# A change to a kernel

A Trainium2 kernel in raw Bass. Each change is traced through the code before it is run; then its result is given, and at the end why.

## The inputs

From the reference program:

~~~python
D_MODEL = 1024
BATCH = 1
SEQ = 512
DEPTH = 1
CHUNK = 64
Q_BLOCK = 128
PLE_DIM = 256
EPS = 1e-6
NEG_INF = -1e30
MLA_HEADS = 8
MLA_Q_RANK = 256
MLA_KV_RANK = 128
MLA_NOPE = 64
MLA_ROPE = 32
MLA_QK = MLA_NOPE + MLA_ROPE
MLA_V = 64
ROPE_THETA = 10000.0
DIFF_HEADS = 4
DIFF_QK = 64
DIFF_V = 2 * DIFF_QK
MIX_WIDTH = MLA_HEADS * MLA_V + DIFF_HEADS * DIFF_V
NUM_BUCKETS = 32
MAX_DISTANCE = 1024
D_FF = 2816
CONV_WIDTH = 3
OFF_Q_LAT = 0
OFF_KV_LAT = OFF_Q_LAT + MLA_Q_RANK
OFF_K_ROPE = OFF_KV_LAT + MLA_KV_RANK
OFF_DIFF_Q = OFF_K_ROPE + MLA_ROPE
OFF_DIFF_K = OFF_DIFF_Q + DIFF_HEADS * 2 * DIFF_QK
OFF_DIFF_V = OFF_DIFF_K + DIFF_HEADS * 2 * DIFF_QK
IN_COLS = OFF_DIFF_V + DIFF_HEADS * DIFF_V
ATT_HEADS = 8
ATT_HEAD_DIM = 128
KV_LATENT = 256
IDX_HEADS = 8
IDX_DIM = 64
TOPK_MAX = 256
ATT_SCALE = ATT_HEAD_DIM ** -0.5
INDEX_SCALE = (IDX_HEADS ** -0.5) * (IDX_DIM ** -0.5)
DN_HEADS = 8
DN_DK = 128
DN_DV = 128
CONV_WIDTH_2 = 4
N_GROUPS = 4
EXPERT_TOPK = 2
def setup_inputs(seed=0):
    out = dict(first_inputs(seed))
    for name, value in second_inputs(seed + 1).items():
        if name != "x":
            out[name + "_2"] = value
    return out
def setup_inputs(seed=0):
    import zlib
    import numpy as np
    out = dict(_drawn_inputs(seed))
    spreads = {}
    factors = {'q_lat_norm_g': 4.518,
     'kv_lat_norm_g': 3.022,
     'mla_q_norm_g': 3.865,
     'mla_k_norm_g': 3.995,
     'lambda_q2': 7.09,
     'conv_b': 4.727,
     'ple_norm_g': 2.765,
     'b_ada_2': 3.912,
     'kv_norm_g_2': 22.82,
     'dn_norm_g_2': 22.091}
    for name, (base, spread) in spreads.items():
        noise = np.random.default_rng([zlib.crc32(name.encode()), seed]).standard_normal(out[name].shape)
        drawn = base * np.exp(spread * noise) if base else spread * noise
        out[name] = jnp.asarray(drawn.astype(out[name].dtype))
    for name, factor in factors.items():
        out[name] = (out[name] * factor).astype(out[name].dtype)
    return out
~~~

## The kernel

This version passes the check below. Parts that the changes do not touch are left out, as marked.

~~~python
import math
from collections import Counter
from contextlib import ExitStack
import numpy as np
import concourse.bass as bass
from concourse import mybir
ALU = mybir.AluOpType
ACT = mybir.ActivationFunctionType
AX = mybir.AxisListType
F32 = mybir.dt.float32
I32 = mybir.dt.int32
P = 128
SEQ, D = 512, 1024
NT, KD = SEQ // P, D // P
# ... lines 15 to 28 left out
CONV2 = 4
GROUPS, PER_GROUP = 4, 8
EXPERTS, EFF = 32, 512
OFF_QATT = 0
OFF_CKV = 1024
OFF_QIDX = OFF_CKV + KV_LAT
OFF_KIDX = OFF_QIDX + IDX_H * IDX_D
OFF_WIDX = OFF_KIDX + IDX_D
OFF_QKV = OFF_WIDX + IDX_H
OFF_AB = OFF_QKV + 3 * 1024
OFF_Z = OFF_AB + 16
OFF_GATE = OFF_Z + 1024
N_IN2 = OFF_GATE + 2048
# ... lines 42 to 55 stand in the diff
        out[name] = (at, n)
        at += n
    return out, at
CONSTS, N_CONST = layout([
    ("ident", 128),
    ("upper", 128), ("upper_strict", 128), ("lower", 128), ("ones", 128), ("iota", 128),
    ("token", NT), ("block_start", BLOCKS + 1), ("key_bias", EXPERTS),
    ("cos", NT * 16), ("sin", NT * 16), ("chunk_mask", 512), ("causal_mask", 512),
    ("level0", 128), ("level0_t", 128), ("levels_t", 6 * 128)])
COLS, N_COLS = layout([
    ("attn_norm_g", KD), ("ffn_norm_g", KD), ("ple_norm_g", KD), ("q_lat_norm_g", 2),
    ("kv_lat_norm_g", 1), ("kv_norm_g_2", 2), ("c_2", KD), ("conv_b", FT), ("b_ada_2", 48),
    ("conv_w", CONV1 * FT), ("conv_w_2", CONV2 * 24)])
# ... lines 69 to 72 left out
def shape_constants():
    c = np.zeros((P, N_CONST), np.float32)
    def put(name, v):
        a, n = CONSTS[name]
        c[:, a:a + n] = np.asarray(v, np.float32).reshape(P, n)
    i, j = np.arange(P)[:, None], np.arange(P)[None, :]
    put("ident", i == j)
    freq = (np.float32(10000.0) ** (-np.arange(16, dtype=np.float32) / np.float32(16))).astype(np.float32)
    ang = np.arange(SEQ, dtype=np.float32)[:, None] * freq
    put("cos", np.cos(ang).reshape(NT, P, 16).transpose(1, 0, 2))
    put("sin", np.sin(ang).reshape(NT, P, 16).transpose(1, 0, 2))
    diag = np.zeros((P, 512), np.float32)
    diag[:, 384:] = np.where(j // CHUNK <= i // CHUNK, 0.0, NEG)
    put("chunk_mask", diag)
    diag[:, 384:] = np.where(j <= i, 0.0, NEG)
    put("causal_mask", diag)
    put("upper", i <= j)
    put("upper_strict", i < j)
    put("lower", i >= j)
    put("ones", np.ones((P, P)))
    put("iota", np.broadcast_to(j, (P, P)))
# ... lines 94 to 101 stand in the diff
    put("level0", level(0))
    put("level0_t", level(0).T)
    put("levels_t", np.concatenate([level(n).T for n in range(1, 7)], axis=1))
    rel = np.arange(640) - 511
    half, exact = BUCKETS // 2, BUCKETS // 4
    n = np.abs(rel)
    big = exact + (np.log(np.maximum(n, 1).astype(np.float32) / np.float32(exact))
                   / np.float32(math.log(MAX_DISTANCE / exact)) * np.float32(half - exact)).astype(np.int32)
    bucket = (rel > 0) * half + np.where(n < exact, n, np.minimum(big, half - 1))
    one_hot = (bucket[None, :] == np.arange(BUCKETS)[:, None]).astype(np.float32)
    return c, one_hot
def build(nc, t, out):
    SC1 = [nc.dram_tensor("relative_bias_lines", (P, DIFF_H, 640), F32, kind="Internal").ap(),
           nc.dram_tensor("x_rows", (SEQ, D), F32, kind="Internal").ap(),
           nc.dram_tensor("expert_rows", (2 * SEQ, D), F32, kind="Internal").ap()]
    bias_line, x_rows, y_rows = SC1
    with ExitStack() as ctx:
        def sem(name):
            return ctx.enter_context(nc.semaphore(name))
        FREE_FLOATS = 53096
        mem = ctx.enter_context(nc.sbuf_tensor("mem", [P, FREE_FLOATS], F32))
        top = [0]
        def place(at, *dims):
            n = int(np.prod(dims))
            assert at + n <= FREE_FLOATS, (at, dims)
            v = mem[:, at:at + n]
            if len(dims) == 2:
                v = v.rearrange("p (a b) -> p a b", a=dims[0])
            if len(dims) == 3:
                v = v.rearrange("p (a b c) -> p a b c", a=dims[0], b=dims[1])
            return v
        def keep(*dims):
            at = top[0]
            top[0] += int(np.prod(dims))
            return place(at, *dims)
# ... lines 137 to 139 left out
        gate_rows = keep(2, D)
# ... lines 141 to 143 left out
        x = keep(NT, D)
        work = top[0]
# ... lines 146 to 149 left out
        def column(name, k=None):
            a, n = COLS[name]
            return col[:, a:a + n] if k is None else col[:, a + k:a + k + 1]
# ... lines 153 to 157 left out
        def tiny(n):
            a = cut["tiny"]
            cut["tiny"] += n
            assert cut["tiny"] <= 640
# ... lines 162 to 179 left out
        SLOT, SLOTS = 4096, 3
        ring = work
        hT = place(ring + SLOTS * SLOT, KD, SEQ)
        A0 = ring + (SLOTS + 1) * SLOT
        def areas(parts):
            at, o = A0, {}
            for name, dims in parts:
                o[name] = place(at, *dims)
                at += int(np.prod(dims))
            assert at <= FREE_FLOATS, (at, FREE_FLOATS)
# ... lines 190 to 194 left out
        heads = place(pT_at, 2, 768)
        square = place(pT_at + 1536, 1024)
        latT = place(pT_at + 2560, 3, SEQ)
        rope_t = S1["s"][:, 0, :].rearrange("p (a b c) -> p a b c", a=4, b=8)
        xn = S1["pT"].rearrange("p a b c -> p (a b c)")[:, 0:2 * D].rearrange("p (a b) -> p a b", a=2)
# ... lines 200 to 204 left out
        staging = place(ring + SLOTS * SLOT, 3, P)
        cond_b = place(A0 + 24192, KD, P)
        flat_s = S1["s"].rearrange("p a b -> p (a b)")
        one_hot, rel_table = flat_s[:, 512:1152], flat_s[:, 1152:1156]
        rel_wide = flat_s[:, 1156:1668].rearrange("p (a b) -> p a b", a=4)
        bias_head = S1["yT"].rearrange("p a b -> p (a b)")[:, 0:4 * 640].rearrange("p (a b) -> p a b", a=4)
        S2 = areas([("act", (FT, SEQ)), ("conv", (2, SEQ)),
                    ("sig", (2, SEQ)), ("tmp", (SEQ,)), ("p", (NT, PLE)), ("pleT", (2, SEQ)), ("xn", (2, D))])
        S3 = areas([("qT", (8, SEQ)), ("q_idx", (4, SEQ)), ("k_idx", (SEQ,)), ("small", (NT, 344)),
                    ("kvT", (2, SEQ)), ("kT", (8, SEQ)), ("v", (NT, D)), ("sel", (3, SEQ)),
                    ("score", (SEQ,)), ("s", (3, SEQ)), ("pT", (1, NT, SEQ))])
        S4 = areas([("yT", (8, SEQ)), ("dnT", (8, SEQ)), ("q", (HG, SEQ)), ("k", (HG, SEQ)), ("v", (HG, SEQ)),
                    ("z", (NT, HG * DH))]
                   + [(n, (HG, P)) for n in ("tmp", "decay", "A", "AT", "qk", "qkT", "k_tail", "k_bg", "v_b",
                                             "X", "XT", "L0", "L1", "u", "wT", "state")]
# ... lines 220 to 227 stand in the diff
            a = at[0]
            at[0] += int(np.prod(dims))
            return place(a, *dims)
        def wide_at(i):
            return place(PLACE_AT[i], KD, EFF)
        def down_at(i):
            return place(PLACE_AT[i], EFF // P, D)
        xg = moe(D)
        xgT = moe(2, KD, P)
        hb = moe(EFF)
# ... lines 238 to 245 stand in the diff
        choice = [moe(NT, 32), moe(NT, 32)]
        rank = moe(NT, 32)
        n_of_e, key, place_of, row_of, past, spare_n, spare_end, jump = (moe(32) for _ in range(8))
        dest_all = moe(2 * NT)
        dest = [dest_all[:, 0:NT], dest_all[:, NT:2 * NT]]
        count, place_in = moe(2 * NT), moe(2 * NT)
        gate_of = [moe(NT), moe(NT)]
        token_key = moe(2, NT)
        r_m1, r_m2, r_t = moe(NT), moe(NT), moe(NT)
        rev = moe(8)
        order_f = moe(EXPERTS + SPARE)
        w_route = place(M0 + 3 * D, KD, 36)
        flat_T = xgT.rearrange("p a b c -> p (a b c)")
        ge = flat_T[:, 0:2 * NT * (BLOCKS + 1)].rearrange("p (a b) -> p a b", a=2 * NT)
        in_block = flat_T[:, 512:512 + 2 * NT * BLOCKS].rearrange("p (a b) -> p a b", a=2 * NT)
        both, wide = (flat_T[:, a:a + NT * 32].rearrange("p (a b) -> p a b", a=NT) for a in (768, 896))
        slot_row, slot_past = flat_T[:, 1024:1024 + BLOCKS], flat_T[:, 1088:1088 + BLOCKS]
        slot_hot = xg.rearrange("p (a b) -> p a b", a=2 * NT)
        pairs_of = place(M0 + 3 * D, EXPERTS, EXPERTS)
        assert BLOCKS == EXPERTS
        ints = ctx.enter_context(nc.sbuf_tensor("ints", [P, 3 * BLOCKS + SPARE + 1], I32))
        slot_token = ints[:, 0:BLOCKS]
        order_i = ints[:, BLOCKS:2 * BLOCKS + SPARE]
        slot_to = ints[:, 2 * BLOCKS + SPARE:3 * BLOCKS + SPARE]
        spare_i = ints[:, 3 * BLOCKS + SPARE:3 * BLOCKS + SPARE + 1]
        banks = [ctx.enter_context(nc.psum_tensor(f"bank{i}", [P, 512], F32)) for i in range(8)]
        dve_full, dve_free = sem("dve_ring_full"), sem("dve_ring_free")
        act_full, act_free = sem("act_ring_full"), sem("act_ring_free")
        loaded = sem("inputs_loaded")
        x_loaded = sem("x_loaded")
        p_loaded = sem("p_loaded")
        ln_loaded = sem("ln_rows_loaded")
        ln2_loaded = sem("ln_rows_2_loaded")
        route_loaded = sem("route_weights_loaded")
        w_full = [sem(f"weights_in_slot{i}") for i in range(SLOTS)]
        w_free = sem("weights_used_early")
        dve_step, act_step, pool_step = sem("dve_step"), sem("act_step"), sem("pool_step")
        var_ready, std_ready = sem("variance_ready"), sem("deviation_ready")
        tp_ready = sem("rows_to_transpose_ready")
        s_ready, e_ready, p_ready = sem("scores_masked"), sem("scores_exp"), sem("probabilities_ready")
        silu_in, silu_out = sem("conv_ready"), sem("silu_ready")
        sig_out, sig_used = sem("gates_ready"), sem("gates_used")
        to_act, from_act = sem("dve_to_act"), sem("act_to_dve")
        to_pe = sem("dve_to_pe")
        to_pool, from_pool = sem("dve_to_pool"), sem("pool_to_pe")
        line_out, bias_in = sem("bias_line_written"), sem("bias_loaded")
        x_spilled = sem("x_rows_written")
        expand_loaded = sem("expansion_weights_loaded")
        items = []
        def w3(ap):
            return ap.rearrange("(k p) n -> p k n", p=P)
        def item(name, *loads):
            items.append((name, loads))
        def slot_view(n, k, width, extra=0):
            return place(ring + (n % SLOTS) * SLOT + extra, k, width)
        def add(name, src, k, width):
            n = len(items)
            item(name, (slot_view(n, k, width), w3(src)))
        W = {k: v[0] if len(v.shape) > 2 or k.startswith("w_") else v for k, v in t.items()}
# ... lines 305 to 312 left out
        for a, n in ff_chunks:
            add("gate", W["w_gate"][:, a:a + n], KD, n)
            add("up", W["w_up"][:, a:a + n], KD, n)
        down_parts = [(0, 8), (8, 8), (16, 6)]
        for c in range(2):
            for k0, nk in down_parts:
                add("down", W["w_down"][k0 * P:(k0 + nk) * P, c * 512:(c + 1) * 512], nk, 512)
        add("ple_proj", W["w_ple_proj"], 2, D)
# ... lines 321 to 323 left out
        n = len(items)
# ... lines 325 to 331 left out
        n = len(items)
# ... lines 333 to 341 left out
        for c in range(2):
            for name, src in (("gate_a", wi2[:, OFF_GATE + c * 512:OFF_GATE + (c + 1) * 512]),
                              ("br_a", W["w_br_att_2"][:, c * 512:(c + 1) * 512]),
                              ("gate_d", wi2[:, OFF_GATE + D + c * 512:OFF_GATE + D + (c + 1) * 512]),
                              ("br_d", W["w_br_dn_2"][:, c * 512:(c + 1) * 512])):
                add(name, src, KD, 512)
# ... lines 348 to 350 left out
        for n, (_, loads) in enumerate(items):
            slot_total[n % SLOTS] += 16 * len(loads)
            slot_need.append(slot_total[n % SLOTS])
        item_done = []
        mark = {}
        units = [(h, q) for h in range(8) for q in range(NT)]
        diff_units = [(h, q) for h in range(DIFF_H) for q in range(NT)]
        def spare_blocks(eng):
            return eng.value_load(spare_i[0:1, 0:1], min_val=0, max_val=SPARE)
        def members(b):
            if b < SINGLES:
                return (b,)
# ... lines 363 to 375 stand in the diff
        mod_written, mod_back = sem("modulation_written"), sem("modulation_by_row")
        place_full = [sem(f"expert_weights_in_place{i}") for i in range(PLACES)]
        gate_full, up_full, silu_done, hb_ready = (sem(n) for n in ("gate_full", "up_full", "silu_done", "hidden"))
        ht_full, ht_taken, y_full = sem("hidden_turned"), sem("hidden_turned_taken"), sem("y_full")
        y0_taken, y1_taken = sem("y_left_taken"), sem("y_right_taken")
        y_stored = [sem(f"y_stored{i}") for i in range(2)]
        y_back = [sem(f"y_gathered{q}") for q in range(NT)]
        x_done, out_stored = sem("x_done"), sem("out_stored")
        tables_ready, experts_known = sem("tables_ready"), sem("experts_known")
        def flat(v):
            return v.rearrange("p a b -> p (a b)")
        def inner_at(v, n):
            return v.to_broadcast([P, v.shape[1], n])
        flat_y = S1["yT"].rearrange("p a b -> p (a b)")
        wq = flat_y[:, 0:1536].rearrange("p (a b) -> p a b", a=2)
# ... lines 391 to 395 left out
        for name, (a, n) in COLS.items():
            k = 0
            src = t[name]
            src = src.rearrange("a b n -> (a b n)") if len(src.shape) == 3 else src.rearrange("a n -> (a n)")
            src = src.rearrange("(r p) -> r p", p=P)
            while k < n:
                g, r = divmod(a + k, P)
                m = min(n - k, P - r)
                first_loads.append((staging[r:r + m, g, :], src[k:k + m, :]))
                k += m
        for name, (a, n) in ROWS.items():
            first_loads.append((rows(name), spread(name, n)))
        for j in range(2):
            first_loads.append((gate_rows[:, j, :], spread("b_ada_2", D, (2 + 3 * j) * D)))
# ... lines 410 to 413 left out
        def _(pe):
# ... lines 415 to 422 left out
            def full(last, ring_name):
                done[ring_name] += 1
                last.then_inc(dve_full if ring_name == "dve" else act_full, 1)
            def taken(ring_name):
                pe.wait_ge(dve_free if ring_name == "dve" else act_free, done[ring_name])
            def weights(name):
                n = nxt["item"]
                assert items[n][0] == name, (items[n][0], name)
                pe.wait_ge(w_full[n % SLOTS], slot_need[n])
                nxt["item"] += 1
                return [v for v, _ in items[n][1]]
            def used(ring_name=None):
                item_done.append((dve_full, done["dve"]) if ring_name == "dve" else (act_full, done["act"]))
# ... lines 436 to 438 left out
            def product(o, pairs):
                for i, (l, r) in enumerate(pairs):
# ... lines 441 to 452 left out
            def turn(ring_name, sources, width=P):
                b = bank(ring_name)
                for i, s in enumerate(sources):
                    last = pe.transpose(b[0:width, i * P:(i + 1) * P], s, ident)
                full(last, ring_name)
            def turn_x(from_xn):
                for q in range(NT):
                    if from_xn:
                        to_wait(tp_ready)
                        src = xnb[:, q % 2, :]
                    else:
                        src = x[:, q, :]
                    for hf in range(2):
                        turn("dve", [src[:, (4 * hf + k) * P:(4 * hf + k + 1) * P] for k in range(4)])
# ... lines 467 to 505 left out
            def head_turns(G, width):
# ... lines 507 to 509 left out
                src = heads[:, u % 2, 0:G * width].rearrange("p (g d) -> p g d", g=G)
                per = 4
                for a in range(0, G, per):
                    turn("act", [src[:, a + i, :] for i in range(per)], width)
                mark["heads", u] = done["act"]
# ... lines 515 to 532 left out
            def attention(name, qT, kT, K, v_of, out_of, pT, beside=None):
# ... lines 534 to 539 left out
                def turns(n):
                    h, q = units[n]
                    to_wait(p_ready)
                    src = sbuf[:, n % 3, :]
                    turn("act", [src[:, k * P:(k + 1) * P] for k in range(q + 1)])
                    mark[name, "T", n] = done["act"]
                def values(h):
                    b = bank("dve")
                    pe.wait_ge(act_free, mark[name, "T", 4 * h + 3])
# ... lines 549 to 553 left out
                    mark[name, "PV", h] = done["dve"]
# ... lines 555 to 571 left out
            for q in range(NT):
                head_turns2 = head_turns
                for _ in range(2):
# ... lines 575 to 578 left out
                    mark["heads", u] = done["act"]
# ... lines 580 to 588 left out
            def diff_turns(n):
# ... lines 590 to 592 left out
                mark["diff", "T", n] = done["act"]
            def diff_values(n):
                h, q = diff_units[n]
                b = bank("dve")
                pe.wait_ge(act_free, mark["diff", "T", n])
                full(product(b[:, 0:P], [(S1["pT"][:, n % 2, k, 0:P], S1["dv"][:, k, h * P:(h + 1) * P])
                                         for k in range(q + 1)]), "dve")
                mark["diff", "PV", n] = done["dve"]
# ... lines 601 to 616 left out
            mark["attention added"] = done["dve"]
            xnb = S2["xn"]
            turn_x(True)
            for a, n in ff_chunks:
                for name in ("gate", "up"):
# ... lines 622 to 624 left out
            for c in range(2):
                open_banks = []
                for i, (k0, nk) in enumerate(down_parts):
                    w = weights("down")[0]
                    for q in range(NT):
                        if i == 0:
                            n = done["dve"] + q
                            pe.wait_ge(dve_free, n - 3)
                            open_banks.append(banks[n % 4])
# ... lines 634 to 637 left out
                        if i == 2:
                            last.then_inc(dve_full, 1)
                    if i < 2:
                        last.then_inc(w_free, 1)
                        nxt["wfree"] += 1
                        item_done.append((w_free, nxt["wfree"]))
# ... lines 644 to 651 left out
            item_done.append(None)
            at_item = len(item_done) - 1
# ... lines 654 to 663 left out
            item_done[at_item] = (dve_full, done["dve"])
# ... lines 665 to 712 left out
            for g in range(2):
# ... lines 714 to 726 left out
                B = S4
                def some(ring_name, heads_, lhs, rhs):
                    b = bank(ring_name)
                    for i, h in enumerate(heads_):
# ... lines 731 to 739 left out
                for ch in range(NT):
# ... lines 741 to 750 left out
                    mark["AT", g, ch] = done["act"]
                    to_wait(to_pe)
                    for lv in range(6):
                        to_wait(from_pool)
                        turned_at = []
                        for half in HALVES:
# ... lines 757 to 760 left out
                            turned_at.append(done["act"])
                        mark["T", g, ch, lv] = done["act"]
# ... lines 763 to 765 left out
                        for half, at_ in zip(HALVES, turned_at):
                            pe.wait_ge(act_free, at_)
# ... lines 768 to 789 left out
            for c in range(2):
# ... lines 791 to 793 left out
                mark["branch", 2 * c] = done["dve"]
# ... lines 795 to 798 left out
                mark["branch", 2 * c + 1] = done["dve"]
# ... lines 800 to 809 left out
            mark["x normalised"] = nxt[to_pe]
# ... lines 811 to 813 left out
            mark["routed"] = done["dve"]
# ... lines 815 to 825 left out
            full(product(b[:, 0:BLOCKS], [(slot_hot[:, n, :], in_block[:, n, :]) for n in range(2 * NT)]), "dve")
            taken("dve")
            taken("act")
            assert nxt["item"] == len(items) == len(item_done)
# ... lines 830 to 836 left out
            def weights_here(n, kind, view):
                out_ = []
                for m in members(SEQUENCE[n]):
                    i = load_of[n, kind, m]
                    pe.wait_ge(place_full[place_of_load[i]], 16 * turn_of_load[i])
                    out_.append(view(place_of_load[i]))
                return out_
            def expert_product(o, lhs, ws, cols, kk):
                if len(ws) == 1:
                    return product(o, [(lhs[:, k, :], ws[0][:, k, cols]) for k in range(kk)])
                for k in range(kk):
                    for side, w in enumerate(ws):
# ... lines 849 to 852 left out
            def expert_block(n, last=False):
                pe.wait_ge(xt_taken, 2 * n + 2)
                every = slice(0, EFF)
                expert_product(banks[2][:, :], xgT[:, n % 2, :, :], weights_here(n, "gate", wide_at), every, KD)\
                    .then_inc(gate_full, 1)
                expert_product(banks[3][:, :], xgT[:, n % 2, :, :], weights_here(n, "up", wide_at), every, KD)\
# ... lines 859 to 866 left out
                wd = weights_here(n, "down", down_at)
                for half, y_taken in enumerate((y0_taken, y1_taken)):
# ... lines 869 to 873 left out
            for n in range(MAIN):
                expert_block(n, last=(n == MAIN - 1))
            pe.wait_ge(tables_ready, 1)
            with pe.If(spare_blocks(pe) > 0):
                expert_turns(MAIN)
                for n in range(MAIN, BLOCKS):
                    expert_block(n, last=(n == BLOCKS - 1))
        @block.vector
        def _(dve):
            n_of = Counter()
            def V(ins, signal=None):
                signal = dve_step if signal is None else signal
# ... lines 886 to 888 left out
            def take():
                n = n_of["taken"]
                n_of["taken"] += 1
                dve.wait_ge(dve_full, n + 1)
# ... lines 893 to 906 left out
            def norm_heads(dst, src, G, width, gain, sq, signal=None):
                sq = sq[:, 0:G * width].rearrange("p (g d) -> p g d", g=G)
                V(tt(sq, src, src, ALU.mult))
# ... lines 910 to 912 left out
                V(tt(dst, src, inner(stat8[:, 0:G], width), ALU.mult))
                V(tt(dst, dst, over(gain, G), ALU.mult), signal)
            def turned_in(q, gain, shift=None):
                for hf in range(2):
# ... lines 917 to 919 left out
                    if shift is None:
# ... lines 921 to 924 left out
            def norm_x(buf, sq, gain):
# ... lines 926 to 928 left out
                scale_var(stat[:, 0:NT], D, EPS, var_ready)
# ... lines 930 to 954 left out
            norm_x(xn, flat(S1["yT"])[:, 3 * D:4 * D], column("attn_norm_g"))
# ... lines 956 to 991 left out
            def heads_free(u):
                if u >= 2 and ("heads", u - 2) in mark:
                    dve.wait_ge(act_full, mark["heads", u - 2])
# ... lines 995 to 1015 left out
            def attention(name, s, scale, bias_of, put, beside=None):
                def score(n):
                    h, q = units[n]
                    w = (q + 1) * P
                    if n >= 3:
                        dve.wait_ge(act_full, mark[name, "T", n - 3])
                    b = take()
                    V(stt(s[:, n % 3, 0:w], b[:, 0:w], -scale, bias_of(q), ALU.mult, ALU.subtract), dve_free)
# ... lines 1024 to 1032 left out
                for n in range(N + 1):
# ... lines 1034 to 1039 left out
                    if n >= 5 and (n - 5) % 4 == 0:
                        put(take(), (n - 5) // 4)
                put(take(), 7)
# ... lines 1043 to 1047 left out
            for q in range(NT):
                for j, (src, g) in enumerate(((S1["dq"], "diff_q_norm_g"), (S1["dk"], "diff_k_norm_g"))):
                    u = 8 + 2 * q + j
                    heads_free(u)
                    norm_heads(heads[:, j, 0:512].rearrange("p (g d) -> p g d", g=8),
                               src[:, q, :].rearrange("p (g d) -> p g d", g=8), 8, 64, rows(g), square, tp_ready)
# ... lines 1054 to 1056 left out
            def diff_score(n):
                h, q = diff_units[n]
                w = (q + 1) * P
                if n >= 3:
                    dve.wait_ge(act_full, mark["diff", "T", n - 3])
# ... lines 1062 to 1071 left out
            for n, (h, q) in enumerate(diff_units):
# ... lines 1073 to 1093 left out
            def conv(b, dst, taps_, w_col, bias, signal):
                if bias is None:
# ... lines 1096 to 1153 left out
            for q in (1, 2, 3):
# ... lines 1155 to 1162 left out
                for _ in range(TOPK // 8):
# ... lines 1164 to 1171 left out
            B = S4
            for g in range(2):
# ... lines 1174 to 1189 left out
                for part, name in enumerate("qkv"):
                    for i in range(4):
                        if part:
                            before = B["qkv"[part - 1]][:, i, :]
                            dve.wait_ge(silu_out, FT + 12 * g + 4 * (part - 1) + i + 1)
                            sq = flat(B[("tmp", "decay")[i % 2]])
                            V(tt(sq, before, before, ALU.mult), to_pe)
# ... lines 1197 to 1199 left out
                        if part:
                            wait_next(from_act)
                            V(dve.reciprocal(sq, sq))
                            V(stt(before, before, DH ** -0.5 if part == 1 else 1.0, sq, ALU.mult, ALU.mult))
# ... lines 1204 to 1220 left out
                for ch in range(NT):
# ... lines 1222 to 1226 left out
                    dve.wait_ge(act_free, mark["AT", g, ch])
# ... lines 1228 to 1330 left out
            V(stt(key, n_of_e, 32.0, const("key_bias"), ALU.mult, ALU.add))
            V(tt(pairs_of, over(key, EXPERTS), inner(key, EXPERTS), ALU.is_gt))
            V(dve.tensor_reduce(place_of, pairs_of, AX.X, ALU.add))
            V(ts(past, place_of, float(SINGLES), float(HALF), ALU.min, ALU.mult))
            V(stt(row_of, place_of, float(HALF), past, ALU.mult, ALU.add))
            V(ts(past, place_of, float(SINGLES), -float(HALF), ALU.is_ge, ALU.mult))
# ... lines 1337 to 1344 left out
            V(ts(jump, jump, float(P), float(MAIN * P), ALU.mult, ALU.add))
# ... lines 1346 to 1355 left out
            V(tt(ge, over(const("block_start"), N2), inner(dest_all, BLOCKS + 1), ALU.is_le))
            V(dve.tensor_reduce(count, ge[:, :, 1:BLOCKS + 1], AX.X, ALU.add))
            V(tt(in_block, ge[:, :, 0:BLOCKS], ge[:, :, 1:BLOCKS + 1], ALU.subtract))
            for j in range(2):
                o = in_block[:, j * NT:(j + 1) * NT, :]
                V(ts(token_key[:, j, :], const("token"), float(j * SEQ - EMPTY), None, ALU.add))
                V(tt(o, o, inner(token_key[:, j, :], BLOCKS), ALU.mult))
            V(stt(place_in, count, -float(P), dest_all, ALU.mult, ALU.add))
            V(tt(slot_hot, over(const("iota"), N2), inner(place_in, P), ALU.is_equal), to_pe)
            V(tt(pairs_of, over(place_of, EXPERTS), inner(const("iota")[:, 0:EXPERTS], EXPERTS), ALU.is_equal))
            V(tt(pairs_of, pairs_of, over(const("iota")[:, 0:EXPERTS], EXPERTS), ALU.mult))
            V(dve.tensor_reduce(order_f[:, 0:EXPERTS], pairs_of, AX.X, ALU.add))
            o = pairs_of[:, 0:SPARE, :]
            V(tt(o, over(spare_end, SPARE), inner(const("iota")[:, 0:SPARE], EXPERTS), ALU.is_le))
            V(dve.tensor_reduce(order_f[:, EXPERTS:EXPERTS + SPARE], o, AX.X, ALU.add))
            V(ts(order_f, order_f, float(EXPERTS - 1), None, ALU.min))
            V(dve.tensor_copy(order_i, order_f), experts_known)
            V(dve.tensor_copy(spare_i, spare_end[:, EXPERTS - 1:EXPERTS]))
            V(ts(slot_row, take()[:, 0:BLOCKS], float(EMPTY), None, ALU.add), dve_free)
# ... lines 1375 to 1386 left out
            def block_out(n, last=False):
# ... lines 1388 to 1392 left out
                if n >= 2:
                    dve.wait_ge(y_stored[n % 2], 16 * (n // 2))
                for half, y_taken in enumerate((y0_taken, y1_taken)):
                    dve.wait_ge(y_full, 2 * n + half + 1)
                    at_ = slice(half * 512, half * 512 + 512)
                    tt(yb[:, n % 2, at_], banks[5 + half][:, :], gate_rows[:, 1, at_], ALU.mult).then_inc(y_taken, 1)
            dve.wait_ge(mod_back, 16)
            x_in(0)
            for n in range(MAIN):
                block_out(n, last=(n == MAIN - 1))
            dve.wait_ge(tables_ready, 1)
            with dve.If(spare_blocks(dve) > 0):
                x_in(MAIN)
                for n in range(MAIN, BLOCKS):
                    block_out(n, last=(n == BLOCKS - 1))
            dve.wait_ge(ln2_loaded, 32)
            for q in range(NT):
                dve.wait_ge(y_back[q], 16)
                V(stt(tail_y, y_of[:, 2 * q, :], gate_of[0][:, q:q + 1], x[:, q, :], ALU.mult, ALU.add))
                V(stt(x[:, q, :], y_of[:, 2 * q + 1, :], gate_of[1][:, q:q + 1], tail_y, ALU.mult, ALU.add), var_ready)
                if q:
                    normalised(q - 1, ln_rows[:, 0, :], ln_rows[:, 1, :], x_done)
            normalised(NT - 1, ln_rows[:, 0, :], ln_rows[:, 1, :], x_done)
        @block.scalar
        def _(act):
            n_of = Counter()
            def C(ins, signal=None):
                signal = act_step if signal is None else signal
                ins.then_inc(signal, 1)
                n_of[signal] += 1
                act.wait_ge(signal, n_of[signal])
            def take():
# ... lines 1425 to 1431 left out
            def root(s):
                wait_next(var_ready)
                C(act.activation(s, s, ACT.Sqrt), std_ready)
            def spread_of(q, junk):
                wait_next(var_ready)
                mean, dev = stat[:, q:q + 1], stat[:, 4 + q:5 + q]
                C(act.activation(junk, x[:, q, :], ACT.Copy, scale=-1.0 / D, accum_out=mean))
                C(act.activation(junk, x[:, q, :], ACT.Square, bias=mean, accum_out=dev))
                C(act.activation(dev, dev, ACT.Sqrt, bias=ln_eps_col, scale=1.0 / D), std_ready)
            def copy_out(dst, src):
                C(act.activation(dst, src, ACT.Copy), act_free)
            act.wait_ge(loaded, 16 * n_loads)
            wait_next(to_act)
            C(act.activation(lam[:, 0:2], lam[:, 0:2], ACT.Exp))
            C(act.activation(a_neg, rows("a_log_2"), ACT.Exp))
            act.wait_ge(dve_free, 3)
            C(act.activation(cond, column("c_2"), ACT.Silu), from_act)
# ... lines 1449 to 1459 left out
            def attention(name, s, pT):
                nbuf = pT.shape[1]
                def exp(n):
# ... lines 1463 to 1465 left out
                    C(act.activation(v, v, ACT.Exp, bias=neg_max[:, n % 4:n % 4 + 1], scale=-1.0,
                                     accum_out=row_sum[:, n % 4:n % 4 + 1]), e_ready)
                def turned(n):
                    h, q = units[n]
                    if h >= nbuf and q == 0:
                        act.wait_ge(dve_full, mark[name, "PV", h - nbuf])
# ... lines 1472 to 1485 left out
            for n in range(len(diff_units) + 1):
                if n < len(diff_units):
                    w = (diff_units[n][1] + 1) * P
                    for m in range(2):
# ... lines 1490 to 1492 left out
                        C(act.activation(v, v, ACT.Exp, bias=neg_max[:, j:j + 1], scale=-1.0,
                                         accum_out=row_sum[:, j:j + 1]), e_ready)
                if n >= 1:
                    q = diff_units[n - 1][1]
                    if n >= 3:
                        act.wait_ge(dve_full, mark["diff", "PV", n - 3])
# ... lines 1499 to 1504 left out
            for m in range(FT):
                wait_next(silu_in)
                C(act.activation(S2["act"][:, m, :], S2["conv"][:, m % 2, :], ACT.Silu), silu_out)
            root(stat[:, 0:NT])
            for i in range(8):
                if i >= 2:
                    act.wait_ge(sig_used, i - 1)
                C(act.activation(S2["sig"][:, i % 2, :], take()[:, :], ACT.Sigmoid), act_free)
                C(act.activation(stat8[:, 15:16], eps_col, ACT.Copy), sig_out)
# ... lines 1514 to 1519 left out
            C(act.activation(beta, sm[:, :, 336:344], ACT.Sigmoid))
            au = sm[:, :, 264:272]
            C(act.activation(au, au, ACT.Exp, scale=-1.0))
            C(act.activation(au, au, ACT.Ln, bias=const("ones")[:, 0:1]), from_act)
            wait_next(to_act)
            C(act.activation(eg, eg, ACT.Exp), from_act)
# ... lines 1526 to 1533 left out
            B = S4
            for g in range(2):
                for part, name in enumerate("qkv"):
                    for i in range(4):
                        if part:
                            C(act.activation(flat(B[("tmp", "decay")[i % 2]]), take()[:, :], ACT.Sqrt,
                                             bias=eps_col), act_free)
                            C(act.activation(stat8[:, 15:16], eps_col, ACT.Copy), from_act)
                        wait_next(silu_in)
                        C(act.activation(B[name][:, i, :], B[name][:, i, :], ACT.Silu), silu_out)
                for q in range(NT):
                    C(act.activation(B["z"][:, q, :], take()[:, :], ACT.Silu), act_free)
# ... lines 1546 to 1549 left out
                def decays(ch):
                    wait_next(to_act)
                    C(act.activation(tail, tail, ACT.Exp))
                    C(act.activation(g_last[ch % 2], g_last[ch % 2], ACT.Exp))
                    C(act.activation(B["decay"], B["decay"], ACT.Exp), from_act)
# ... lines 1555 to 1574 left out
            for c in range(2):
                for part in range(2):
                    for m in range(4):
                        j = 2 * c + part
                        if j:
                            act.wait_ge(dve_free, mark["branch", j - 1] - 3 + m)
                        C(act.activation(S5["sig"][:, m, :], take()[:, :], ACT.Sigmoid), act_free)
                        C(act.activation(stat8[:, 15:16], eps_col, ACT.Copy), sig_out)
            for q in range(NT):
                spread_of(q, ln1_junk)
            wait_next(to_act)
            C(act.activation(e_tmp[:, :, 0:4], e_tmp[:, :, 0:4], ACT.Exp), from_act)
            wait_next(to_act)
            C(act.activation(r_m2, r_m2, ACT.Exp), from_act)
            def expert_block(n):
                b = SEQUENCE[n]
                act.wait_ge(gate_full, n + 1)
                act.activation(hb, banks[2][:, :], ACT.Silu).then_inc(silu_done, 1)
                act.wait_ge(ht_full, n + 1)
                act.activation(hbT.rearrange("p a b -> p (a b)"), banks[4][:, :], ACT.Copy).then_inc(ht_taken, 1)
                if n == MAIN - 1:
                    act.wait_ge(x_back, 16)
                    for q in range(NT):
                        C(act.activation(x[:, q, :], x[:, q, :], ACT.Copy, scale=2.0 ** 0.25))
            for n in range(MAIN):
                expert_block(n)
            act.wait_ge(tables_ready, 1)
            with act.If(spare_blocks(act) > 0):
                for n in range(MAIN, BLOCKS):
                    expert_block(n)
            for q in range(NT):
                spread_of(q, yb[:, 1, :])
        @block.gpsimd
        def _(pool):
            n_of = Counter()
            pool.wait_ge(dve_free, 3 + 2 * NT + 2 * DIFF_H)
            pool.dma_start(bias_line, bias_head).then_inc(line_out, 16)
            pool.wait_ge(line_out, 16)
            pool.wait_ge(dve_full, mark["mla", "PV", 7])
            for h in range(DIFF_H):
                src = bass.AP(tensor=bias_line.tensor, offset=h * 640 + 127,
                              ap=[[DIFF_H * 640 - 1, P], [1, 512]])
                pool.dma_start(diff_bias[:, h, :], src).then_inc(bias_in, 16)
            pool.wait_ge(dve_free, mark["attention added"])
# ... lines 1619 to 1623 left out
            for g in range(2):
                for ch in range(NT):
                    pool.wait_ge(act_free, mark["AT", g, ch])
                    for lv in range(6):
                        if lv >= 2:
                            pool.wait_ge(act_full, mark["T", g, ch, lv - 2])
                        mask = const("levels_t", 6)[:, lv, :][:, None, :].to_broadcast([P, HG, P])
                        pool.tensor_tensor(S4[f"L{lv % 2}"], S4["AT"], mask, ALU.mult).then_inc(from_pool, 1)
            pool.wait_ge(dve_full, mark["branch", 0])
            for j, name in enumerate(("ln_g_2", "ln_b_2")):
                src = bass.AP(tensor=t[name].tensor, offset=0, ap=[[0, P], [1, D]])
                pool.dma_start(ln1_rows[:, j, :], src).then_inc(ln_loaded, 16)
            pool.wait_ge(to_pe, mark["x normalised"])
# ... lines 1637 to 1639 left out
            pool.dma_start(x_rows.rearrange("(q p) n -> p q n", p=P), x).then_inc(x_spilled, 16)
            def gather(n):
                if n:
                    pool.wait_ge(xt_full, 2 * n)
                pool.indirect_dma_start(out=xg, out_offset=None, in_=x_rows,
                                        in_offset=bass.IndirectOffsetOnAxis(ap=slot_token[:, SEQUENCE[n]:SEQUENCE[n] + 1], axis=0),
                                        bounds_check=SEQ - 1, oob_is_err=False)\
                    .then_inc(x_gathered, 16)
            def scatter(n):
                pool.wait_ge(y0_taken, n + 1)
                pool.wait_ge(y1_taken, n + 1)
                pool.indirect_dma_start(out=y_rows, in_=yb[:, n % 2, :], in_offset=None,
                                        out_offset=bass.IndirectOffsetOnAxis(ap=slot_to[:, SEQUENCE[n]:SEQUENCE[n] + 1], axis=0),
                                        bounds_check=2 * SEQ - 1, oob_is_err=False).then_inc(y_stored[n % 2], 16)
            pool.wait_ge(x_spilled, 16)
            pool.wait_ge(tables_ready, 1)
            gather(0)
            for n in range(MAIN):
                if n + 1 < MAIN:
                    gather(n + 1)
                scatter(n)
            with pool.If(spare_blocks(pool) > 0):
                gather(MAIN)
                for n in range(MAIN, BLOCKS):
                    if n + 1 < BLOCKS:
                        gather(n + 1)
                    scatter(n)
                for s in range(2):
                    pool.wait_ge(y_stored[s], 16 * (BLOCKS // 2))
            for s in range(2):
                pool.wait_ge(y_stored[s], 16 * (MAIN // 2))
            for q in range(NT):
                pool.dma_start(y_of[:, 2 * q:2 * q + 2, :],
                               y_rows.rearrange("(j q p) n -> q p j n", j=2, p=P)[q]).then_inc(y_back[q], 16)
        @block.sync
        def _(sp):
            for dst, src in first_loads:
                sp.dma_start(dst, src).then_inc(loaded, 16)
            sp.dma_start(x, t["x"][0].rearrange("(q p) n -> p q n", p=P)).then_inc(x_loaded, 16)
            for n, (_, loads) in enumerate(items):
                if n == 4:
                    sp.wait_ge(line_out, 16)
                    sp.dma_start(wq, w3(W["w_uq"])).then_inc(expand_loaded, 16)
                    sp.dma_start(wkv, w3(W["w_ukv"])).then_inc(expand_loaded, 16)
                if n >= SLOTS:
                    sp.wait_ge(*item_done[n - SLOTS])
# ... lines 1686 to 1707 stand in the diff
                dst = down_at(at_) if kind == "down" else wide_at(at_)
                sp.dma_start(dst, src.rearrange("e (p k) n -> p (e k) n", p=P)).then_inc(place_full[at_], 16)
            for i in range(n_main):
                load(i)
            sp.wait_ge(y_full, 2 * (MAIN - 1))
            sp.dma_start(x, x_rows.rearrange("(q p) n -> p q n", p=P)).then_inc(x_back, 16)
            for j, name in enumerate(("ln_g_2", "ln_b_2")):
                src = bass.AP(tensor=t[name].tensor, offset=D, ap=[[0, P], [1, D]])
                sp.dma_start(ln_rows[:, j, :], src).then_inc(ln2_loaded, 16)
            sp.wait_ge(tables_ready, 1)
            with sp.If(spare_blocks(sp) > 0):
                for i in range(n_main, len(moe_loads)):
                    load(i)
            for q in range(NT):
                sp.wait_ge(x_done, q + 1)
                sp.dma_start(out[0, q * P:(q + 1) * P, :], x[:, q, :]).then_inc(out_stored, 16)
            sp.wait_ge(out_stored, 16 * NT)
# ... lines 1725 to 1732 left out
def program(nc, inputs):
    arrays, t = {}, {}
    consts = dict(zip(_CONST_NAMES, shape_constants()))
    for name in (*_CONST_NAMES, *_NAMES):
        a = np.ascontiguousarray(consts[name] if name in consts else inputs[name])
        arrays[f"in_{name}"] = a
        t[name] = nc.dram_tensor(f"in_{name}", a.shape, F32, kind="ExternalInput").ap()
    out = nc.dram_tensor("out", (1, SEQ, D), F32, kind="ExternalOutput").ap()
# ... lines 1741 to 1749 left out
~~~

## The check

Each version is built for the chip and then run in the instruction-level simulator with its race detector on. The run must end, and the outputs must be finite and agree with the reference within bounds. A version can fail by a data race, a semaphore race, a deadlock, NaN or inf, wrong values, a read of memory that it has not written, or a refusal by the build. The simulator fills memory that was never written with NaN and refuses most reads of bytes that still belong to an earlier tile.

## Change 1, to the kernel above

~~~diff
--- before.py
+++ after.py
@@ -42,14 +42,15 @@
 HG = 4
 HALVES = ((0, 1), (2, 3))
 BIG = -3e38
-FIXED = 3
-SINGLES, TWINS, SPARE = 8, 12, 12
+FIXED = 2
+SINGLES, TWINS, SPARE = 6, 13, 13
 MAIN = SINGLES + TWINS
 BLOCKS = MAIN + SPARE
 HALF = P // 2
 EMPTY = 4096
-SEQUENCE = [0, BLOCKS - SPARE - 1] + [b for i in range(1, SINGLES) for b in (i, SINGLES + i - 1)]
-SEQUENCE += [b for b in range(BLOCKS) if b not in SEQUENCE]
+ORDER_OF_KINDS = "STTSTSTSTSTTSTTTTTT"
+SEQUENCE = [(SINGLES if kind == "T" else 0) + ORDER_OF_KINDS[:i].count(kind) for i, kind in enumerate(ORDER_OF_KINDS)]
+SEQUENCE += range(MAIN, BLOCKS)
 def layout(parts):
     at, out = 0, {}
     for name, n in parts:
@@ -94,8 +95,7 @@
     put("token", i + P * np.arange(NT)[None, :])
     put("block_start", np.broadcast_to(P * np.arange(BLOCKS + 1)[None, :], (P, BLOCKS + 1)))
     e = np.arange(EXPERTS)
-    first = np.where(e == 0, 2.0 ** 20, np.where(e < FIXED, -e * 2.0 ** 20, 0.0))
-    put("key_bias", np.broadcast_to((first - e)[None, :], (P, EXPERTS)))
+    put("key_bias", np.broadcast_to((np.maximum(FIXED - e, 0) * 2.0 ** 20 - e)[None, :], (P, EXPERTS)))
     def level(n):
         b = 1 << n
         return (i // (2 * b) == j // (2 * b)) & ((i // b) % 2 == 1) & ((j // b) % 2 == 0)
@@ -220,8 +220,8 @@
                    + [("result", (2, HG, P))])
         result, result_sq = S4["result"][:, 0, :, :], S4["result"][:, 1, :, :]
         S5 = areas([("yT", (8, SEQ)), ("dnT", (8, SEQ)), ("sig", (4, SEQ)), ("mg", (8, SEQ)), ("tmp", (SEQ,))])
-        PLACES, SPARE_PLACES = 10, 6
-        PLACE_AT = [work + i * SLOT for i in (8, 4, 5, 2, 0, 1, 6, 7, 3)] + [work - NT * D]
+        PLACES, SPARE_AT = 10, (0, 3, 6, 7, 8, 9)
+        PLACE_AT = [work - NT * D if i is None else work + i * SLOT for i in (8, 4, 5, 2, 0, None, 6, 7, 3, 1)]
         M0 = work + (PLACES - 1) * SLOT
         at = [M0]
         def moe(*dims):
@@ -238,8 +238,8 @@
         hbT = moe(EFF // P, P)
         yb = place(CONSTS["chunk_mask"][0], 2, D)
         ln1_rows, ln1_junk = yb, xg
-        y_of = place(PLACE_AT[6], 2 * NT, D)
-        ln_rows, tail_y = place(PLACE_AT[8], 2, D), place(PLACE_AT[8] + 2 * D, D)
+        y_of = place(PLACE_AT[1], 2 * NT, D)
+        ln_rows, tail_y = place(PLACE_AT[4], 2, D), place(PLACE_AT[4] + 2 * D, D)
         logit = moe(NT, 36)
         g_hot, e_in, e_tmp = moe(NT, 4), moe(NT, 8), moe(NT, 8)
         hot = [moe(NT, 8), moe(NT, 8)]
@@ -363,13 +363,31 @@
             if b < MAIN:
                 return (SINGLES + 2 * (b - SINGLES), SINGLES + 2 * (b - SINGLES) + 1)
             return (EXPERTS + b - MAIN,)
-        FIXED_AT = {0: 0, EXPERTS - 2: 1, EXPERTS - 1: 2}
-        moe_loads = [(n, kind, m) for n in range(BLOCKS) for kind in ("gate", "up", "down")
-                     for m in members(SEQUENCE[n])]
-        load_of = {key_: i for i, key_ in enumerate(moe_loads)}
-        n_main = sum(n < MAIN for n, _, _ in moe_loads)
-        place_of_load = [i % PLACES if i < n_main else (i - n_main) % SPARE_PLACES for i in range(len(moe_loads))]
-        turn_of_load = [place_of_load[:i + 1].count(place_of_load[i]) for i in range(len(moe_loads))]
+        uses = [(n, kind, m) for n in range(BLOCKS) for kind in ("gate", "up", "down") for m in members(SEQUENCE[n])]
+        early = [u for u in uses if u[2] < FIXED]
+        main_uses = [u for u in uses if u[0] < MAIN]
+        moe_loads = early + [u for u in main_uses if u not in early]
+        n_main = len(moe_loads)
+        moe_loads += uses[n_main:]
+        load_of = {u: i for i, u in enumerate(moe_loads)}
+        place_of_load, load_after, holds = [], [], [None] * PLACES
+        free_places = list(range(PLACES))
+        released = iter(main_uses)
+        for i, u in enumerate(moe_loads[:n_main]):
+            if not free_places:
+                free_places.append(place_of_load[load_of[next(released)]])
+            at_ = free_places.pop(0)
+            load_after.append(holds[at_])
+            place_of_load.append(at_)
+            holds[at_] = i
+        for i in range(n_main, len(moe_loads)):
+            at_ = SPARE_AT[(i - n_main) % len(SPARE_AT)]
+            load_after.append(holds[at_])
+            place_of_load.append(at_)
+            holds[at_] = i
+        assert all(b is None or moe_loads[b][0] < moe_loads[i][0] or moe_loads[b][0] == moe_loads[i][0]
+                   and moe_loads[b][1] == "gate" != moe_loads[i][1] for i, b in enumerate(load_after))
+        turn_of_load = [place_of_load[:i + 1].count(at_) for i, at_ in enumerate(place_of_load)]
         xt_full, xt_taken, x_scaled = sem("x_turned"), sem("x_turned_taken"), sem("x_scaled")
         x_gathered = sem("x_gathered")
         x_back = sem("x_rows_read_back")
@@ -1686,22 +1704,21 @@
                 for dst, src in loads:
                     sp.dma_start(dst, src).then_inc(w_full[n % SLOTS], 16)
             place_free = [(dve_full, mark["branch", 0]), (dve_full, mark["branch", 2]), (dve_full, mark["branch", 3]),
-                          item_done[len(items) - 3], item_done[len(items) - 2], item_done[len(items) - 1],
+                          item_done[len(items) - 3], item_done[len(items) - 2], (x_spilled, 16),
                           (to_pe, mark["x normalised"]), (to_pe, mark["x normalised"]), (dve_full, mark["routed"]),
-                          (x_spilled, 16)]
+                          item_done[len(items) - 1]]
             def load(i):
                 at_ = place_of_load[i]
-                if i < PLACES:
-                    sp.wait_ge(*place_free[i])
+                if load_after[i] is None:
+                    sp.wait_ge(*place_free[at_])
                 else:
-                    before = max(j for j in range(i) if place_of_load[j] == at_)
-                    n_, kind_, _ = moe_loads[before]
+                    n_, kind_, _ = moe_loads[load_after[i]]
                     used_ = {"gate": (gate_full, n_ + 1), "up": (up_full, n_ + 1), "down": (y_full, 2 * n_ + 2)}[kind_]
                     sp.wait_ge(*used_)
                 _, kind, m = moe_loads[i]
                 w = t[{"gate": "w_gate_2", "up": "w_up_2", "down": "w_down_2"}[kind]][0]
-                if m in FIXED_AT:
-                    src = w[FIXED_AT[m]:FIXED_AT[m] + 1, :, :]
+                if m < FIXED:
+                    src = w[m:m + 1, :, :]
                 else:
                     sp.wait_ge(experts_known, 1)
                     src = w[bass.ds(sp.value_load(order_i[0:1, m:m + 1], min_val=0, max_val=EXPERTS - 1), 1), :, :]
~~~

### Trace

1. The hunks in order.
 - Constants: FIXED 3→2, SINGLES 8→6, TWINS 12→13, SPARE 12→13. MAIN goes 20→19, BLOCKS stays 32, and SEQUENCE comes from a string of kinds.
 - `key_bias`: experts 0 and 1 get large positive keys.
 - PLACE_AT is permuted, with `x` now place 5 and ring slot 1 now place 9. SPARE_AT replaces SPARE_PLACES.
 - `y_of` moves to PLACE_AT[1]; `ln_rows`/`tail_y` move to PLACE_AT[4].
 - Load planning: early loads first, then FIFO release of places, with `load_after`.
 - SP: `place_free` is reordered, `load` uses `load_after`, and fixed experts index directly.

2. Shapes. 6 + 2*13 = 32 experts, and 19 + 13 = 32 blocks, so `assert BLOCKS == EXPERTS` holds. `order_f` grows by one float and `ints` by one word. `ge` still takes 8*33 = 264 of its 512 columns. These are small.

3. SEQUENCE. "STTSTSTSTSTTSTTTTTT" has 19 letters, with S at 0, 3, 5, 7, 9 and 12 (six) and thirteen T. S gives 0..5 and T gives 6..18, so each main block appears once. `range(MAIN, BLOCKS)` appends 19..31. It is a permutation.

4. Keys. Expert 0 gets 2*2^20 and expert 1 gets 2^20 - 1. The others reach at most about 512*32 = 16384. All are exact below 2^24. `place_of` counts larger keys, so experts 0 and 1 take places 0 and 1, which agrees with `src = w[m:m + 1, :, :]` for m < 2.

5. Do the places collide with late blocks?
 - Early loads 0..5 (experts 0 and 1) take places 0..5, and loads 6..9 (position 1 gate and up) take 6..9.
 - Load 10 takes the place of use 0, place 0; 11 takes 1; 12 takes 2. Use 3 is load 6, so loads 13..16 take 6..9.
 - Loads 17, 18, 19 take 0, 1, 2; loads 20..23 take 6..9; load 24 takes 0. Uses 15..17 are loads 3..5, so loads 25, 26, 27 take 3, 4, 5.
 - From 28 on, use index equals load index and the period is ten: 1, 2, 6, 7, 8, 9, 0, 3, 4, 5.
 - Loads 90..95 (position 18) take 6, 7, 8, 9, 0, 3, exactly SPARE_AT. Places 1, 2, 4, 5 are last used by position 17.

6. Late overlays. SP reloads `x` (place 5) and `ln_rows` (place 4, 2048 of 4096 floats) after `y_full` 2*(19-1) = 36, meaning positions 0..17 are finished; no use of 4 or 5 follows. `y_of` needs 8192 floats from slot 4, covering slots 4 and 5, which are places 1 and 2. It is written after `y0_taken`/`y1_taken` reach 19. The overlays hold.

7. Does the plan's assert hold, and can SP hang? Load 10 (position 1 down) follows position 0 gate; load 12 (position 2) follows position 0 down; a later load follows a use ten back, in an earlier block. Spare load 96 (position 19) follows load 94 (position 18). Every release belongs to an earlier block, and load order follows use order apart from the early six. No cycle shows.

8. First-use waits by address. Slot 8 keeps branch 0; slots 4 and 5 keep branches 2 and 3; slots 2 and 0 keep their items; slot 1, now place 9, keeps the last item; slots 6, 7 and 3 keep theirs; `x` keeps `(x_spilled, 16)`. The order of SP's waits changed, however. Previously the load into `x` was index 9, behind index 8's wait on `mark["routed"]`. Now it is load 5, before the waits on "x normalised" and "routed". The spill waits only for `to_pe` at "x normalised" as far as printed. `turn_x` has a path reading `src = x[:, q, :]` on PE, and hT (slot 3) is what routing needs. Is PE done transposing `x` when the spill has landed? The old "routed" wait visibly gave that order. PE lines 800-809 and pool lines 1637-1639 are left out, so this stays a plausible second race, not proved.

9. MAIN is now odd: what of the two-deep `y_stored`? `scatter(n)` increments `y_stored[n % 2]` by 16. Trips: n=0 gives sem0 = 16, n=1 gives sem1 = 16. At n=9, sem1 becomes 80. At n=17, sem1 = 9*16 = 144. At n=18, sem0 = 10*16 = 160. In `block_out(18)`, DVE waits for `y_stored[0]` at 16*9 = 144, which is scatters 0..16 of even parity; this protects `yb` correctly.

10. The end of the pool stream: `for s in range(2): pool.wait_ge(y_stored[s], 16 * (MAIN // 2))`. MAIN // 2 = 9, so both waits are for 144. For s=1 that is complete. For s=0 it is one scatter short: 144 was already reached before scatter 18 could be issued, since DVE's wait in step 9 precedes `y0_taken` 19. The wait is therefore satisfied at once, with scatter 18 in flight. With the former 20, both were 160 and exact.

11. What follows: pool issues `y_back` DMAs reading all of `y_rows`, including rows scatter 18 writes through `slot_to`. Does sharing the gpsimd queue order them? The Trainium skill's page "DMA: Bandwidth & Descriptors" states that a DMA reading what an earlier one wrote must wait for its completion semaphore; the same queue does not order them. No later wait covers sem0 = 160.

12. Could the spare branch hide this? Inside `pool.If` the waits are 16*(32//2) = 256 for both, which cover every scatter. That happens only with a positive spare count. With 1024 assignments over 32 experts the mean is 32, and a spare needs a place-6-or-later expert above 64 (or a leading one above 128). The count is data, but the retuned split suggests zero is usual; then the race stands.

13. Other uses of the odd MAIN. `xt_taken` 2n+2 and `gate_full` n+1 count linearly. The junk `yb[:, 1, :]` in `spread_of` follows scatter 17, covered by sem1 = 144. These close.

14. Weighing: the certain count fault is the final `y_stored[0]` wait, short by 16, leaving the last main scatter unordered with the read of `y_rows` in DRAM. The possible earlier one is the weight load into `x` against PE's transposes. Both have the same kind. Forecast: the race detector reports a data race, unless spare blocks run and the omitted lines order the `x` load.

Verdict before the run: it fails with a data race (chance of passing: 10 in 100).

### Result

The version failed with a data race.

~~~text
RaceCondition: Single-core race (core 0)
WRITE(mem) without proper synchronization with prior op READ(mem) which is PE instruction #3580, but this WRITE is only synchronized with PE instructions through #3579. The current op is SDMA packets on HWDGE queue of SP (qSPDynamicHW) engines 0,1,2,3,4,5,6,7,8,9,10,11,12,13,14,15 (#105 on engine 0).
Prior Instruction I-5105 :  PE Matmult wait:S[dve_ring_free]>=521 out=[dt.float32@bank0_set:[[512, 128], [1, 128]]] in=[dt.float32@mem_set:[[53096, 128], [1, 128]], dt.float32@mem_set+6981:[[53096, 128], [1, 128]]] start_tensor_calc=True stop_tensor_calc=True is_transpose=True tile_size=(128, 128) tile_position=(0, 0) 
Current Instruction I-14658 :  SP DMACopy wait:S[x_rows_written]>=16 out=[dt.float32@mem_set+6981:[[53096, 128], [1, 4096]]] in=[dt.float32@in_w_down_2_set+524288:[[4096, 128], [1, 4096]]] queue=qSPDynamicHW mode=Copy oob_is_err=True cce_op=AluOpType.bypass single_packet=False ant_dge_precooked=True  update:S[expert_weights_in_place5]+=16
~~~

## Trying a fix

Step 8 found it: I-14658 is load 5, expert 1's down weights, filling `x` at 6981 after only `x_rows_written`, while transpose I-5105 (PE #3580) reads it. Place 5 must also wait for `mark["routed"]`. Step 10's short `y_stored[0]` wait is mended too: 160, not 144.

~~~diff
--- before.py
+++ after.py
@@ -1686,5 +1686,5 @@
                     pool.wait_ge(y_stored[s], 16 * (BLOCKS // 2))
             for s in range(2):
-                pool.wait_ge(y_stored[s], 16 * (MAIN // 2))
+                pool.wait_ge(y_stored[s], 16 * ((MAIN + 1 - s) // 2))
             for q in range(NT):
                 pool.dma_start(y_of[:, 2 * q:2 * q + 2, :],
@@ -1711,4 +1711,6 @@
                 at_ = place_of_load[i]
                 if load_after[i] is None:
+                    if at_ == 5:
+                        sp.wait_ge(dve_full, mark["routed"])
                     sp.wait_ge(*place_free[at_])
                 else:
~~~

SP again writes over `x` only behind both the routing product and the spill, as before the change. Routing appears to need none of loads 5 to 9, so the earlier wait should not deadlock. The final pool waits become 160 and 144, the exact totals of ten and nine scatters. The main risk is another overlap in left-out lines, hidden by the first race; the printed plan and overlays show none. Chance of passing: 86 in 100.

The patched version failed with a data race.

~~~text
RaceCondition: Single-core race (core 0)
READ(mem) without proper synchronization with prior op WRITE(mem) which is Activation instruction #716, but this READ is only synchronized with Activation instructions through #715.
Prior Instruction I-13962 : ACT Activation wait:S[x_rows_read_back]>=16 out=[dt.float32@mem_set+6981:[[53096, 128], [1, 1024]]] in=[dt.float32@mem_set+6981:[[53096, 128], [1, 1024]], 0, 1.189207115002721, 0] func=ActivationFunctionType.Copy  update:S[act_step]++1
[cut]
~~~

### A second try, on top of the first

The first fault is gone and a second, which it hid, now shows. I-13962 is the scalar engine's scaling of `x[:, 0, :]` after `x_rows_read_back`, instruction #716; the reader is ordered only through #715. The message is cut before the reader, which is likely the vector engine's first `V(stt(tail_y, ...))`. Its printed waits are `y_back` and `ln2_loaded`. They lead back to `y_full`, hence to the last `ht_taken`, which the scalar engine raises before it scales. The scaling raises only `act_step`. A spare block would have joined the two through its own `ht_taken`; likely the old split, with its fixed small experts, ran one and the new `FIXED` and `SINGLES` do not. The repair must order every scaling before the tail, with or without spares. A separate semaphore disturbs no left-out count.

~~~diff
--- before.py
+++ after.py
@@ -400,4 +400,5 @@
         y_back = [sem(f"y_gathered{q}") for q in range(NT)]
         x_done, out_stored = sem("x_done"), sem("out_stored")
+        x_rescaled = sem("x_rescaled")
         tables_ready, experts_known = sem("tables_ready"), sem("experts_known")
         def flat(v):
@@ -1427,4 +1428,5 @@
             for q in range(NT):
                 dve.wait_ge(y_back[q], 16)
+                dve.wait_ge(x_rescaled, q + 1)
                 V(stt(tail_y, y_of[:, 2 * q, :], gate_of[0][:, q:q + 1], x[:, q, :], ALU.mult, ALU.add))
                 V(stt(x[:, q, :], y_of[:, 2 * q + 1, :], gate_of[1][:, q:q + 1], tail_y, ALU.mult, ALU.add), var_ready)
@@ -1614,5 +1616,5 @@
                     act.wait_ge(x_back, 16)
                     for q in range(NT):
-                        C(act.activation(x[:, q, :], x[:, q, :], ACT.Copy, scale=2.0 ** 0.25))
+                        C(act.activation(x[:, q, :], x[:, q, :], ACT.Copy, scale=2.0 ** 0.25), x_rescaled)
             for n in range(MAIN):
                 expert_block(n)
~~~

Each scaling now raises `x_rescaled` on completion, and the vector engine waits for q + 1 before reading that row block, so the read follows the write on both branches. The scaling's own wait is `x_back`, which SP sends after `y_full` 36; neither it nor the scalar engine's earlier waits need the vector engine's last loop, so no cycle arises. One more semaphore should fit. What remains is that the unseen reader is another one, or that a further order was lent by the spare branch. Chance of passing: 85 in 100.

The patched version passed the check.

The pass confirms all the patches together; it was not run on a chip. No run tested the `y_stored` hunk alone. The patch cures both reported races but gives up issuing load 5 before routing ends; loads 6 to 9 name sorted experts and wait for `experts_known` in any case. That `mark["routed"]` stands behind PE's last transposes of `x` rests on left-out lines, which the pass supports. `at_ == 5` must be mended if `PLACE_AT` is permuted again. The first try's "the printed plan and overlays show none" is false: the unordered scaling of `x` was printed. That the old split ran a spare block remains a guess.

## Why change 1 failed

The Trainium skill's overview gives the deciding rule: engines run in parallel, and only semaphores order them. A spill that has landed does not say that PE has finished reading. Before the change, load 8's wait on the same SP stream protected the buffer, and load 9, which filled it with a sorted expert, also waited for `experts_known`; load 5 names a fixed expert and skips that wait. `dve_full` is enough because PE raises it in its own order.

The second race falls under the same rule: the scalar engine's wait on its own `act_step` orders nothing on the vector engine. The added semaphore does.

On a chip the weights could overwrite `x` before PE reads it; how often is not run.

The trace in hindsight. Step 8 raised the race that the first run reported, but step 14 ranked it second, as only "possible", behind the `y_rows` race. Step 8 rested on omitted PE and pool lines; the result settles that doubt.

The count fault of step 10 holds in the code, though no message shows it. The patched version's `(MAIN + 1 - s) // 2` gives 10 and 9, thus waits for 160 and 144.

The trace missed a third gap, between the scaling of the reloaded `x` and its use in the vector engine's last loop. Step 6 checked only that the places were free. The run of the first patch showed the write side of that gap, and the patched version closes it with `x_rescaled`. The reader is inferred, since the message is cut; the pass agrees with it. Step 12 asked whether a spare branch could hide the `y_rows` race; the same question applied here.

To carry over. When a change permutes buffers or the order in which one queue issues loads, check for each buffer which earlier wait on that queue had covered its last reader, because a wait attached to another entry may have been the only protection. When a block count turns odd, recount each per-parity total. Where a branch may be skipped, check that the order it lends is also supplied without it.
